# A change to a kernel

A Trainium2 kernel in raw Bass. Each change is traced through the code before it is run; then its result is given, and at the end why.

## The inputs

From the reference program:

~~~python
D_MODEL = 1024
BATCH = 1
SEQ = 1024
DEPTH = 2
GRID_W = 64
CTX_LEN = 256
N_MIXERS = 4
N_A = (DEPTH + 3) // N_MIXERS
N_B = (DEPTH + 2) // N_MIXERS
N_C = (DEPTH + 1) // N_MIXERS
N_D = DEPTH // N_MIXERS
EPS = 1e-6
ROPE_THETA = 10000.0
Q_BLOCK = 128
D_RNN = 1280
RG_BLOCKS = 8
RG_BW = D_RNN // RG_BLOCKS
RG_CONV = 4
RG_CONV_LEFT = 2
RG_C = 8.0
NA_HEADS = 16
NA_DH = D_MODEL // NA_HEADS
NA_KR = 8
NA_KC = 16
GQA_HEADS = 16
GQA_KV = 4
GQA_GROUP = GQA_HEADS // GQA_KV
GQA_DH = D_MODEL // GQA_HEADS
DIFF_HEADS = 8
DIFF_DH = D_MODEL // (2 * DIFF_HEADS)
D_FF = 2816
FFN_CONV = 3
kernel_name = 'hybrid_interleaved_diffusion_trunk'
_drawn_inputs = setup_inputs
def setup_inputs(seed: int = 0) -> dict:
    key = jax.random.key(seed)
    ks = iter(jax.random.split(key, 40))
    f32 = jnp.float32
    D = D_MODEL
    def nrm(shape, scale):
        return jax.random.normal(next(ks), shape, f32) * scale
    def gain(shape):
        return 1.0 + nrm(shape, 0.05)
    u = jax.random.uniform(next(ks), (N_A, 2, D_RNN), f32, 0.9, 0.999)
    return {
        'x': nrm((BATCH, SEQ, D), 1.0),
        'c': nrm((BATCH, D), 1.0),
        'ctx': nrm((BATCH, CTX_LEN, D), 1.0),
        'c_ctx': nrm((D,), 1.0),
        'mod_w': nrm((DEPTH, D, 6 * D), 0.5 * D ** -0.5),
        'mod_b': nrm((DEPTH, 6 * D), 0.02),
        'norm1_g': gain((DEPTH, D)),
        'norm2_g': gain((DEPTH, D)),
        'rg_w_in': nrm((N_A, D, 2 * D_RNN), D ** -0.5),
        'rg_conv_w': nrm((N_A, RG_CONV, D_RNN), RG_CONV ** -0.5),
        'rg_conv_b': nrm((N_A, D_RNN), 0.02),
        'rg_wa': nrm((N_A, 2, RG_BLOCKS, RG_BW, RG_BW), RG_BW ** -0.5),
        'rg_ba': nrm((N_A, 2, D_RNN), 0.02),
        'rg_wx': nrm((N_A, 2, RG_BLOCKS, RG_BW, RG_BW), RG_BW ** -0.5),
        'rg_bx': nrm((N_A, 2, D_RNN), 0.02),
        'rg_lam': jnp.log(u) - jnp.log1p(-u),
        'rg_w_out': nrm((N_A, D_RNN, D), D_RNN ** -0.5),
        'na_w_in': nrm((N_B, D, 3 * D), D ** -0.5),
        'na_rpb': nrm((N_B, NA_HEADS, 2 * NA_KR - 1, 2 * NA_KC - 1), 0.1),
        'na_w_out': nrm((N_B, D, D), D ** -0.5),
        'gqa_w_in': nrm((N_C, D, (GQA_HEADS + 2 * GQA_KV) * GQA_DH), D ** -0.5),
        'gqa_q_norm': gain((N_C, GQA_DH)),
        'gqa_k_norm': gain((N_C, GQA_DH)),
        'gqa_w_out': nrm((N_C, GQA_HEADS * GQA_DH, D), (GQA_HEADS * GQA_DH) ** -0.5),
        'diff_w_in': nrm((N_D, D, 3 * D), D ** -0.5),
        'diff_lq1': nrm((N_D, DIFF_DH), 0.1),
        'diff_lk1': nrm((N_D, DIFF_DH), 0.1),
        'diff_lq2': nrm((N_D, DIFF_DH), 0.1),
        'diff_lk2': nrm((N_D, DIFF_DH), 0.1),
        'diff_subln_g': gain((N_D, 2 * DIFF_DH)),
        'diff_w_out': nrm((N_D, D, D), D ** -0.5),
        'ffn_w_up': nrm((DEPTH, D, 2 * D_FF), D ** -0.5),
        'ffn_conv_w': nrm((DEPTH, FFN_CONV, 2 * D_FF), FFN_CONV ** -0.5),
        'ffn_conv_b': nrm((DEPTH, 2 * D_FF), 0.02),
        'ffn_w_down': nrm((DEPTH, D_FF, D), D_FF ** -0.5),
        'final_g': gain((D,)),
    }
def setup_inputs(seed=0):
    import zlib
    import numpy as np
    out = dict(_drawn_inputs(seed))
    spreads = {}
    factors = {'norm2_g': 2.751,
     'rg_conv_b': 2.989,
     'rg_ba': 31.759,
     'rg_bx': 8.0,
     'na_rpb': 41.196,
     'ffn_conv_b': 7.325}
    for name, (base, spread) in spreads.items():
        noise = np.random.default_rng([zlib.crc32(name.encode()), seed]).standard_normal(out[name].shape)
        drawn = base * np.exp(spread * noise) if base else spread * noise
        out[name] = jnp.asarray(drawn.astype(out[name].dtype))
    for name, factor in factors.items():
        out[name] = (out[name] * factor).astype(out[name].dtype)
    return out
~~~

## The kernel

This version passes the check below. Parts that the changes do not touch are left out, as marked.

~~~python
from contextlib import ExitStack
import concourse.bass as bass
from concourse import mybir
F32 = mybir.dt.float32
F32R = mybir.dt.float32r
ALU = mybir.AluOpType
ACT = mybir.ActivationFunctionType
AX_X = mybir.AxisListType.X
ds = bass.ds
P = 128
D = 1024
SEQ = 1024
CTX = 256
TOK = SEQ + CTX
KD = D // P
D_RNN = 1280
KR = D_RNN // P
# ... lines 18 to 26 left out
NA_KR, NA_KC = 8, 16
QC = 16
NCB = GW // QC
# ... lines 30 to 35 left out
BANK = 512
SLOT = 3 * BANK
# ... lines 38 to 40 left out
LAT = (0, SEQ)
CTXS = (SEQ, TOK)
# ... lines 43 to 57 left out
def prime(eng, *sems):
    for s, n in sems:
        eng.nop().then_inc(s, n)
# ... lines 61 to 65 left out
    def __init__(self, eng, sem, base=0):
        self.eng, self.sem, self.base, self.n = eng, sem, base, 0
# ... lines 68 to 83 left out
def build(nc, t, out):
# ... lines 85 to 89 left out
    def sem(name):
        phase_sems.append(nc.alloc_semaphore(name))
        return phase_sems[-1]
# ... lines 93 to 97 left out
    m.sem = sem
    m.xT = nc.dram_tensor("scratch_xT", [KD, P, TOK], F32).ap()
    m.yT = nc.dram_tensor("scratch_yT", [KR, P, TOK], F32).ap()
    m.biasT = nc.dram_tensor("scratch_bias", [HEADS, GW, 2 * NA_KR - 1, KC], F32).ap()
# ... lines 102 to 170 left out
    m.bias = w.put("bias", [P, 2, 2, 2, NCH * P])
# ... lines 172 to 262 left out
def vcol(m, name, i, n=1):
    at = VEC_AT[name] + i
    return m.vec[:, at:at + n]
def load_rows(sp, m, w_in, dst, kind, h, j, landed):
    base = (0 if kind == "g" else D_RNN) + HALF * P * h
    dst = dst.rearrange("p (k n) -> p k n", k=KD)
# ... lines 269 to 274 left out
def setup(nc, m):
    t, sem, ps = m.t, m.sem, m.ps
# ... lines 277 to 286 left out
    src = {"mod_b": t["mod_b"][0].rearrange("(n p) -> n p", p=P), "mod_b1": t["mod_b"][1].rearrange("(n p) -> n p", p=P),
# ... lines 288 to 325 left out
    with nc.Block() as block:
# ... lines 327 to 393 left out
        def _(act):
            for dst, a in lam_dmas:
                act.dma_start(dst, a).then_inc(first_in, 16)
            for i in range(NT):
                if i == X_VEC:
                    act.wait_ge(vec_T, 1)
                    nc.scalar.activation(m.vec[:, 0:P], ps[:, MISC:MISC + P], ACT.Copy).then_inc(vec_ready, 1)
                    act.wait_ge(vec_ready, 1)
                    for s, name in enumerate(("c", "c_ctx")):
                        nc.scalar.activation(m.ccol[:, :, s], vcol(m, name, 0, KD), ACT.Silu).then_inc(c_ready, 1)
# ... lines 404 to 407 left out
            nc.scalar.activation(m.root[:, :], m.root[:, :], ACT.Sqrt, bias=m.eps[:, :], scale=1.0 / D).then_inc(rooted, 1)
# ... lines 409 to 411 left out
            ao(nc.scalar.activation(m.lru[:, 0, :], m.lru[:, 0, :], ACT.Exp, scale=-1.0))
            for i, (c, n) in enumerate(chunks(TOK)):
                act.wait_ge(spread, i + 1)
                nc.scalar.activation(m.rstd1[:, c:c + n], ps[:, RSTD_BANK + c:RSTD_BANK + c + n], ACT.Copy).then_inc(rstd_ready, 1)
# ... lines 416 to 418 left out
            nc.scalar.activation(m.lru[:, 3, :], m.lru[:, 2, :], ACT.Tanh, scale=0.5).then_inc(act_ln, 1)
            act.wait_ge(vec_T, 2)
            nc.scalar.activation(m.vec[:, P:N_VEC], ps[:, VEC_BANK:VEC_BANK + N_VEC - P], ACT.Copy).then_inc(vec_ready, 1)
        @block.vector
        def _(dve):
# ... lines 424 to 446 left out
            nc.vector.tensor_scalar(m.lru[:, 4, :], vcol(m, "rg_bx", 0, 2 * KR), 0.5, None, ALU.mult)
# ... lines 448 to 450 left out
            for s in range(2):
                vo(nc.vector.scalar_tensor_tensor(out=m.gain[:, 0, 0, s, :], in0=m.mod[:, 0, s, KD:2 * KD], scalar=1.0,
                                                  in1=vcol(m, "norm1_g", 0, KD), op0=ALU.add, op1=ALU.mult))
def lru_constants(nc, m, dve, vo, a_order, lru_ready, act_ln):
    lam = vcol(m, "rg_lam", 0, 2 * KR)
# ... lines 456 to 460 left out
    vo(nc.vector.tensor_tensor(r[3], r[3], r[0], ALU.subtract))
    vo(nc.vector.reciprocal(r[1], r[1]))
    vo(nc.vector.tensor_tensor(r[3], r[3], r[1], ALU.mult))
    vo(nc.vector.tensor_tensor(r[2], r[2], r[3], ALU.subtract))
# ... lines 465 to 469 left out
    vo(nc.vector.tensor_scalar(r[3], vcol(m, "rg_ba", 0, 2 * KR), 0.5, None, ALU.mult))
class Pieces:
    BANKS = (7, 6, 5)
    def __init__(self, nc, m, tag, l, which, ntok, ztmp, pieces=None):
        self.nc, self.m, self.l, self.which, self.ntok, self.ztmp = nc, m, l, which, ntok, ztmp
# ... lines 475 to 478 left out
        self.scaled, self.high, self.low = [m.sem(f"{tag}_{n}") for n in ("scaled", "high", "low")]
        self.shift = None if which is None else 3 * which * KD
# ... lines 481 to 499 left out
    def root(self, act, c):
# ... lines 501 to 503 left out
        self.nc.scalar.activation(self.m.root[:, at // P:(at + n) // P], self.m.ps[:, b:b + n // P], ACT.Sqrt,
                                  bias=self.m.eps[:, :], scale=1.0 / D).then_inc(self.rooted, 1)
# ... lines 506 to 530 left out
    def place(self, q):
        c, k = divmod(q, KD)
        at, n = self.pieces[c]
        return c, k, at, n, 0 if at < SEQ else 1
    def z_high(self, act, q):
# ... lines 536 to 538 left out
        self.nc.scalar.activation(m.zH[:, k, at:at + n], self.ztmp[:, q % 2, 0:n], ACT.Identity,
                                  bias=m.mod[:, self.l, s, self.shift + k:self.shift + k + 1]).then_inc(self.high, 1)
    def z(self, dve, q):
        nc, m = self.nc, self.m
        if q < self.n * KD:
            c, k, at, n, s = self.place(q)
            dve.wait_ge(self.spread_done, c + 1)
            if q >= 2:
                dve.wait_ge(self.low, q - 1)
            nc.vector.scalar_tensor_tensor(out=self.ztmp[:, q % 2, 0:n], in0=m.res[:, k, at:at + n], scalar=m.gain[:, self.l, self.which, s, k:k + 1],
                                           in1=self.rstd(c), op0=ALU.mult, op1=ALU.mult).then_inc(self.scaled, 1)
        if q > 0:
            c, k, at, n, s = self.place(q - 1)
            dve.wait_ge(self.high, q)
            nc.vector.scalar_tensor_tensor(out=m.zL[:, k, at:at + n], in0=self.ztmp[:, (q - 1) % 2, 0:n],
                                           scalar=m.mod[:, self.l, s, self.shift + k:self.shift + k + 1],
                                           in1=m.zH[:, k, at:at + n].bitcast(F32), op0=ALU.add, op1=ALU.subtract).then_inc(self.low, 1)
    def wait_z(self, pe, c, k):
        pe.wait_ge(self.low, c * KD + k + 1)
# ... lines 558 to 570 left out
def taps(nc, dve, order, dst, src, ws, ntok):
    for shift, w in ws:
        for a, b in segs(ntok):
            lo, hi = max(a, a - shift), min(b, b - shift)
            order(nc.vector.scalar_tensor_tensor(out=dst[:, lo:hi], in0=src[:, lo + shift:hi + shift], scalar=w, in1=dst[:, lo:hi],
                                                 op0=ALU.mult, op1=ALU.add))
def rglru(nc, m, nxt):
    t, sem, ps = m.t, m.sem, m.ps
    raw_in = [sem(f"rg_raw_in{i}") for i in range(3)]
    z_mid_act, z_mid_dve, z_high, z_low, spilled = [sem("rg_" + n) for n in ("z_mid_act", "z_mid_dve", "z_high", "z_low", "spilled")]
    PIECES = chunks(TOK)
# ... lines 582 to 588 stand in the diff
    tanh_done, rest_done, whole_x, gated = [sem("rg_" + n) for n in ("tanh_done", "rest_done", "whole_x", "gated")]
    a_ready, t2_ready, root_ready = [sem("rg_" + n) for n in ("a_ready", "t2_ready", "root_ready")]
    dir_order, scans, summed, g_ready, y_ready, y_out = [sem("rg_" + n) for n in ("dir_order", "scans", "summed", "g_ready", "y_ready", "y_out")]
    mod_in, mod_used, mod_row, mod_T, mod_copied = [sem("rg_" + n) for n in ("mod_in", "mod_used", "mod_row", "mod_T", "mod_copied")]
    z_used, bias_made = sem("rg_z_used"), sem("rg_bias_made")
# ... lines 594 to 598 left out
    REM = HALF - 1
# ... lines 600 to 627 left out
    def raw_count(n):
        return 16 * sum(BLOCK_DMAS[q] for q in range(n % 3, n + 1, 3) if q >= MADE)
    def chain_at(h, b, d):
        return 2 * (HALF * h + b) + d
    def tile(h, j):
# ... lines 633 to 638 stand in the diff
        s = U[unit] % 2 * SLOT
        return ps[:, s:s + TOK]
    def xbuf(j):
        return m.xr[:, :] if j == REM else m.x[:, :]
    def xhigh(j):
        return m.xrH[:, :] if j == REM else m.xH[:, :]
    def xlow(j):
        return m.xrL[:, :] if j == REM else m.xL[:, :]
# ... lines 647 to 657 left out
    def sync(sp):
        for n, (kind, h, j) in enumerate(blocks):
            s = n % 3
            if n < MADE:
                continue
            if n == MADE + 1:
                for k in range(KD):
                    sp.dma_start(m.xT[k], m.res[:, k, :]).then_inc(spilled, 16)
            if n >= 3 + MADE:
                sp.wait_ge(w_ready, n - 2 - MADE)
            if kind in "xg":
                load_rows(sp, m, w_in, m.wraw[:, s, :], kind, h, j, raw_in[s])
            else:
# ... lines 671 to 673 left out
                for g, name in enumerate("ri"):
                    w = gate_w[name][:, NB * h + j].rearrange("d r c -> r d c")
                    for to, of in rows:
                        sp.dma_start(wide[to, g], w[of, :, 0:P]).then_inc(raw_in[s], 16)
                        sp.dma_start(narrow[to, g], w[of, :, P:RG_BW]).then_inc(raw_in[s], 16)
    def gpsimd(gp):
        def modulation(q):
            if q >= 2 * KD:
                return
            if q > 0:
# ... lines 684 to 690 stand in the diff
                gp.wait_ge(scans, 2 * HALF * h)
# ... lines 692 to 698 stand in the diff
                gp.wait_ge(y_ready, tile(h, b))
            nc.gpsimd.tensor_tensor(decay(b), xhigh(b).bitcast(F32), xlow(b).bitcast(F32), ALU.add).then_inc(whole_x, 1)
        def store(h, b):
# ... lines 702 to 708 left out
        def bias_rows(n):
            if n == 0:
                gp.wait_ge(bias_made, 16 * BLANKS)
            for q in range(8 * n, 8 * n + 8):
                first = min(max(q - NA_KC // 2, 0), GW - NA_KC)
                at = first - KC_AT[q // QC]
                gp.dma_start(m.biasT[:, q:q + 1, :, at:at + NA_KC].rearrange("h a r c -> h (a r) c"),
                             t["na_rpb"][0][:, :, first - q + NA_KC - 1:first - q + 2 * NA_KC - 1]).then_inc(bias_made, 16)
        modulation(0)
        gp.wait_ge(z_high, SECOND_AT + 3)
        first_low(gp, nc.gpsimd, 1, 0, KD, z_used)
        modulation(1)
        stack(0, 0)
        q = 2
        for h in range(2):
            for b in range(NB):
                whole(h, b)
# ... lines 726 to 745 left out
        gp.wait_ge(y_out, 16 * (KR - 2))
    def tensor(pe):
        def last_product(s, wH, wL):
            for k in range(KD):
# ... lines 750 to 753 left out
                ins.then_inc(z_used if k < KD - 1 else unit_done, 1)
        def first_pair():
            for c, u in ((0, 0), (0, 1), (1, 0), (2, 0), (1, 1), (2, 1)):
                at, n = PIECES[c]
                for k in range(KD):
                    if u == 0:
                        pe.wait_ge(z_low, split_count(c * KD + k))
# ... lines 761 to 766 stand in the diff
        def modulation(q):
            pe.wait_ge(mod_in, 16 * (q + 1))
            mod_step(nc, m, q % KD, m.modw).then_inc(mod_used, 1)
        first_pair()
        for u, unit in enumerate(units):
# ... lines 772 to 775 left out
            if u >= 2:
                pe.wait_ge(psum_free[s], u // 2)
            at = s * SLOT
            if kind in "xg":
                n = B[unit]
                pe.wait_ge(w_ready, n + 1 - MADE)
# ... lines 782 to 784 left out
                else:
                    product(nc, ps, s, TOK, lambda k: wH[:, k * P:(k + 1) * P], lambda k: wL[:, k * P:(k + 1) * P],
                            lambda k: m.zH[:, k, :], lambda k: m.zL[:, k, :], KD).then_inc(unit_done, 1)
            else:
# ... lines 789 to 795 stand in the diff
                    i = len(KINDS) if kind == "o" else KINDS.index(kind)
                    return w[:, i * P:i * P + P]
                for c, n in chunks(TOK):
                    for i, (w, x) in enumerate(((mH, m.xH), (mH, m.xL), (mL, m.xH), (st, m.xS[0:3 * RB, :]))):
# ... lines 800 to 810 left out
    def place(q):
        c, k = divmod(q, KD)
        at, n = PIECES[c]
        return k, at, n, 0 if at < SEQ else 1
# ... lines 815 to 826 left out
        dst = w[:, n, k0 * P:k1 * P]
        return dst.rearrange("p (k b c) -> p k b c", b=NB, c=RB) if n == 0 else dst.rearrange("p (k c) -> p k c", c=P)
    def first_high(act, n, k0, k1):
        nc.scalar.activation(first_split(m.wH, n, k0, k1), first_raw(n, k0, k1), ACT.Copy).then_inc(z_high, 1)
    def first_low(eng, ns, n, k0, k1, done):
        return ns.tensor_tensor(first_split(m.wL, n, k0, k1), first_raw(n, k0, k1), first_split(m.wH, n, k0, k1).bitcast(F32), ALU.subtract).then_inc(done, 1)
# ... lines 833 to 835 left out
    def z_mid(act, q):
        z, gain, shift = z_terms(q)
        nc.scalar.activation(z, z, ACT.Identity, scale=gain, bias=shift).then_inc(z_mid_act, 1)
    def z_mid_by_dve(dve, q):
        z, gain, shift = z_terms(q)
        if q < READY:
            nc.vector.tensor_scalar(z, z, gain, shift, ALU.mult, ALU.add).then_inc(z_mid_dve, 1)
# ... lines 843 to 846 left out
    def z_high_part(act, q):
        k, at, n, s = place(q)
        z, gain, shift = z_terms(q)
        if q >= READY:
            act.wait_ge(z_mid_dve, q - READY // 2 + 1)
            nc.scalar.activation(m.zH[:, k, at:at + n], z, ACT.Identity, bias=shift).then_inc(z_high, 1)
# ... lines 853 to 857 left out
        nc.scalar.activation(m.zH[:, k, at:at + n], z, ACT.Copy).then_inc(z_high, 1)
    def z_low_part(dve, q):
        k, at, n, s = place(q)
        z, gain, shift = z_terms(q)
        dve.wait_ge(z_high, high_count(q))
        if q < READY:
            nc.vector.tensor_tensor(m.zL[:, k, at:at + n], z, m.zH[:, k, at:at + n].bitcast(F32), ALU.subtract).then_inc(z_low, 1)
        else:
            nc.vector.scalar_tensor_tensor(out=m.zL[:, k, at:at + n], in0=z, scalar=shift, in1=m.zH[:, k, at:at + n].bitcast(F32),
                                           op0=ALU.add, op1=ALU.subtract).then_inc(z_low, 1)
    def scalar(act):
        def split(n):
            if n >= len(blocks):
                return
            act.wait_ge(raw_in[n % 3], raw_count(n))
            if n >= 3:
                act.wait_ge(unit_done, LAST_USE[n - 3] + 1)
            kind = blocks[n][0]
            if kind in "xg":
                nc.scalar.activation(m.wH[:, n % 3, :], m.wraw[:, n % 3, :], ACT.Copy).then_inc(w_high, 1)
            else:
                rows = P if kind == "main" else 3 * RB
                nc.scalar.activation(m.wH[0:rows, n % 3, 0:4 * RG_BW], m.wraw[0:rows, n % 3, 0:4 * RG_BW], ACT.Copy).then_inc(w_high, 1)
        def conv(h, j):
            act.wait_ge(unit_done, U[("x", h, j)] + 1)
            if j == REM and h > 0:
                act.wait_ge(whole_x, HALF * h)
            elif tile(h, j) > 0 and j < REM:
                prior = (h, j - 1) if j > 0 else (h - 1, NB - 1)
                act.wait_ge(unit_done, U[("o",) + prior] + 1)
                act.wait_ge(whole_x, HALF * prior[0] + prior[1] + 1)
            i = tile(h, j)
            nc.scalar.activation(xbuf(j), src_of(("x", h, j)), ACT.Identity, scale=vcol(m, "rg_conv_w", 2 * KR + i),
# ... lines 891 to 898 stand in the diff
                act.wait_ge(whole_x, tile(1, NB - 1) + 1)
            else:
                act.wait_ge(y_out, 16 * tile(h, j))
            nc.scalar.activation(gate_out(h, j), src_of(("g", h, j)), ACT.Gelu_apprx_tanh).then_inc(g_ready, 1)
            act.wait_ge(g_ready, gn(h, j) + 1)
            act.nop().then_inc(psum_free[U[("g", h, j)] % 2], 1)
            split(B[("g", h, j)] + 3)
        def gates(h, b):
            prior = (h, b - 1) if b > 0 else (h - 1, NB - 1)
            for n, kind in enumerate(GATES):
# ... lines 909 to 914 left out
                nc.scalar.activation(m.T[:, i, :], src_of((kind, h, b)), ACT.Tanh, scale=0.5,
                                     bias=lrucol(m, 4 if kind[0] == "i" else 3, KR * int(kind[1]) + tile(h, b))).then_inc(tanh_done, 1)
                act.wait_ge(tanh_done, 4 * (NB * h + b) + n + 1)
                act.nop().then_inc(psum_free[U[(kind, h, b)] % 2], 1)
        def rest(h, b):
# ... lines 920 to 922 left out
            split(B[("main", h, b)] + 3)
            src = src_of(("o", h, b))
            rows = slice(RB * b, RB * b + RB)
            for i, kind in enumerate(KINDS):
                nc.scalar.activation(m.RT[i][rows, :], src[RB * i:RB * i + RB, :], ACT.Tanh, scale=0.5,
                                     bias=lrucol(m, 4 if kind[0] == "i" else 3, KR * int(kind[1]) + tile(h, REM))[rows, :]).then_inc(rest_done, 1)
            act.wait_ge(rest_done, 4 * (NB * h + b) + 4)
            act.nop().then_inc(psum_free[U[("o", h, b)] % 2], 1)
            split(B[("stack", h, b)] + 3)
# ... lines 932 to 934 left out
        def decays(h, b, d):
            n = chain_at(h, b, d)
            i = KR * d + tile(h, b)
# ... lines 938 to 946 left out
            nc.scalar.activation(a, tr, ACT.Exp, scale=lrucol(m, 2, i), bias=lrucol(m, 2, i)).then_inc(a_ready, 1)
        def squares(h, b, d):
            n = chain_at(h, b, d)
            i = KR * d + tile(h, b)
            tr = gate_tile(b, KINDS[2 * d])
            act.wait_ge(a_ready, n + 1)
            nc.scalar.activation(tr, tr, ACT.Tanh, scale=lrucol(m, 0, i), bias=lrucol(m, 0, i)).then_inc(t2_ready, 1)
# ... lines 954 to 958 left out
        def last_high(j):
            act.wait_ge(y_product, 1 if j < REM else 2)
            act.wait_ge(scans, chain_at(1, NB - 1, 1) + 1 if j < REM else chain_at(1, REM, 0) + 1)
            nc.scalar.activation(m.yH8[:, :] if j < REM else m.yH9[:, :], gate_out(1, j), ACT.Copy).then_inc(y_high, 1)
# ... lines 963 to 968 left out
        for q in range(0, READY, 2):
# ... lines 970 to 975 left out
            z_high_part(act, q + 1)
            if q == NQ // 2:
                split(MADE)
# ... lines 979 to 988 stand in the diff
                exponents(h, b, 0)
                root(h, b, 0)
                rest(h, b)
# ... lines 992 to 996 left out
                if b + 1 < NB:
                    conv(h, b + 1)
                    root(h, b, 1)
                    high(h, b + 1)
                    gelu(h, b)
                elif h == 0:
                    conv(1, REM)
# ... lines 1004 to 1006 left out
                    high(1, REM)
# ... lines 1008 to 1010 left out
                    conv(1, 0)
                    high(1, 0)
                    gelu(0, REM)
                else:
# ... lines 1015 to 1020 left out
                    nxt.high(act, 0)
                    nxt.high(act, 1)
                    gelu(1, b)
                    nxt.high(act, 2)
# ... lines 1025 to 1029 left out
                    for k in range(3, KD):
                        nxt.high(act, k)
                    last_high(b)
                    last_high(REM)
    def vector(dve):
        to = Order(dve, taps_order)
        do = Order(dve, dir_order)
        def split(n):
            if n >= len(blocks):
                return
            s = n % 3
            dve.wait_ge(w_high, n + 1 - MADE)
            kind = blocks[n][0]
            if kind in "xg":
                nc.vector.tensor_tensor(m.wL[:, s, :], m.wraw[:, s, :], m.wH[:, s, :].bitcast(F32), ALU.subtract).then_inc(w_ready, 1)
            elif kind == "main":
                nc.vector.tensor_tensor(m.wL[:, s, 0:4 * RG_BW], m.wraw[:, s, 0:4 * RG_BW], m.wH[:, s, 0:4 * RG_BW].bitcast(F32), ALU.subtract).then_inc(w_ready, 1)
            else:
                part = slice(2 * RB, 3 * RB)
                nc.vector.tensor_tensor(m.wH[part, s, 0:4 * RG_BW], m.wraw[part, s, 0:4 * RG_BW], m.wH[part, s, 0:4 * RG_BW].bitcast(F32),
                                        ALU.subtract).then_inc(w_ready, 1)
# ... lines 1051 to 1065 stand in the diff
                dve.wait_ge(rest_done, 4 * NB * (h + 1))
            else:
                dve.wait_ge(tanh_done, 4 * (NB * h + b) + d + 1)
# ... lines 1069 to 1074 left out
        def scan(h, b, d):
# ... lines 1076 to 1078 left out
            if d == 0:
                do(nc.vector.tensor_tensor_scan(out=tr[:, SEQ:TOK], data0=a[:, SEQ:TOK], data1=ti[:, SEQ:TOK],
                                                initial=0.0, op0=ALU.mult, op1=ALU.add))
                nc.vector.tensor_tensor_scan(out=tr[:, 0:SEQ], data0=a[:, 0:SEQ], data1=ti[:, 0:SEQ],
# ... lines 1083 to 1089 left out
        def output(h, b):
# ... lines 1091 to 1094 left out
            split(B[("g", h, b)] + 3)
        def last_low(j):
            dve.wait_ge(y_high, 1 if j < REM else 2)
            nc.vector.tensor_tensor(m.yL8[:, :] if j < REM else m.yL9[:, :], gate_out(1, j),
                                    (m.yH8 if j < REM else m.yH9)[:, :].bitcast(F32), ALU.subtract).then_inc(last_y, 1)
# ... lines 1100 to 1108 left out
        first_low(dve, nc.vector, 0, *FIRST_PARTS[0], z_low)
# ... lines 1110 to 1112 left out
        first_low(dve, nc.vector, 0, *FIRST_PARTS[1], z_low)
        for q in range(0, READY, 2):
# ... lines 1115 to 1119 left out
            if q == NQ // 2:
                split(MADE)
        z_mid_by_dve(dve, READY)
        for q in range(READY, NQ):
# ... lines 1124 to 1133 stand in the diff
                gate_x(h, b, 1)
                prepare(h, b, 0)
                scan(h, b, 0)
                split(B[("main", h, b)] + 3)
                split(B[("stack", h, b)] + 3)
# ... lines 1139 to 1141 left out
                if b + 1 < NB:
                    conv(h, b + 1)
                    prepare(h, b, 1)
                    low(h, b + 1)
# ... lines 1146 to 1148 left out
                elif h == 0:
# ... lines 1150 to 1152 left out
                    conv(1, REM)
# ... lines 1154 to 1158 left out
                    low(1, REM)
# ... lines 1160 to 1164 left out
                    conv(1, 0)
                    low(1, 0)
                    output(0, REM)
                else:
# ... lines 1169 to 1171 left out
                    nxt.low(dve, 0)
                    nxt.low(dve, 1)
                    nxt.low(dve, 2)
# ... lines 1175 to 1179 left out
                    nxt.low(dve, 3)
                    prepare(1, REM, 0)
                    scan(1, REM, 0)
                    nxt.low(dve, 4)
                    output(1, b)
                    nxt.low(dve, 5)
                    prepare(1, REM, 1)
                    scan(1, REM, 1)
                    nxt.low(dve, 6)
                    last_low(b)
                    nxt.low(dve, 7)
# ... lines 1191 to 1194 left out
        for s in range(2):
            nc.vector.scalar_tensor_tensor(out=m.gain[:, 0, 1, s, :], in0=m.mod[:, 0, s, 4 * KD:5 * KD], scalar=1.0,
                                           in1=vcol(m, "norm2_g", 0, KD), op0=ALU.add, op1=ALU.mult).then_inc(mod_copied, 1)
            nc.vector.tensor_scalar(m.gate[:, s, :], m.mod[:, 0, s, 2 * KD:3 * KD], 0.5, None, ALU.mult).then_inc(mod_copied, 1)
        dve.wait_ge(mod_copied, 8)
    part.z_used, part.psum_free, part.unit_done, part.y_out, part.w_ready = z_used, psum_free, unit_done, y_out, w_ready
    part.mod_used, part.mod_copied = mod_used, mod_copied
    part.blocks, part.free_counts, part.whole_x, part.last_y = len(blocks) - MADE, (len(units) + 1) // 2, whole_x, last_y
    part.last_units = U[("o", 1, NB - 1)], U[("g", 1, NB - 1)], U[("g", 1, REM)]
    part.bias_made, part.z_used_early = bias_made, EARLY
# ... lines 1205 to 1208 left out
def rg_out(nc, m, norm, nxt):
    sem, ps = m.sem, m.ps
    K = KR
# ... lines 1212 to 1215 left out
    w_high, w_ready, unit_done = sem("p0_w_high"), sem("p0_w_ready"), sem("p0_unit_done")
# ... lines 1217 to 1223 left out
    part.w_ready, part.unit_done, part.piece_done = w_ready, unit_done, piece_done
# ... lines 1225 to 1236 left out
    def bank_at(mt, c):
        if SLOT_OF[mt] is not None:
            return SLOT_OF[mt] * SLOT + c
        return 5 * BANK + BANK // 2 if c == SEQ else MISC + c
    def load_w(sp, mt):
        cols = slice(mt * P, (mt + 1) * P)
        dst = oraw(mt)
# ... lines 1244 to 1258 left out
    def sync(sp):
# ... lines 1260 to 1267 left out
        for k in range(KD):
            if k < KD - 1:
                sp.wait_ge(rg.z_used, rg.z_used_early + k + 1)
# ... lines 1271 to 1285 left out
    def w_high_of(act, mt):
# ... lines 1287 to 1290 left out
        elif mt == 1:
            act.wait_ge(rg.unit_done, rg.last_units[0] + 1)
            act.wait_ge(rg.whole_x, KR)
# ... lines 1294 to 1297 left out
        nc.scalar.activation(oH(mt), oraw(mt), ACT.Copy).then_inc(w_high, 1)
    def w_low_of(dve, mt):
        dve.wait_ge(w_high, (2, 1)[mt] if mt < 2 else mt + 1)
        nc.vector.tensor_tensor(oL(mt), oraw(mt), oH(mt).bitcast(F32), ALU.subtract).then_inc(w_ready, 1)
    def high(act, k):
        act.wait_ge(y_in[k], 16)
        nc.scalar.activation(yH(k), m.zLraw[:, k, :], ACT.Copy).then_inc(y_high, 1)
    def low(dve, k):
        dve.wait_ge(y_high, k + 1)
        nc.vector.tensor_tensor(yL(k), m.zLraw[:, k, :], yH(k).bitcast(F32), ALU.subtract).then_inc(y_low, 1)
# ... lines 1308 to 1349 left out
    def tensor(pe):
# ... lines 1351 to 1364 left out
        for k in range(K + 2):
            for mt, lag in enumerate((0, 0, 2)):
                if not 0 <= k - lag < K:
                    continue
                if k == lag:
                    if mt < 2:
                        pe.wait_ge(part.prev.psum_free[mt], part.prev.free_counts)
# ... lines 1372 to 1444 left out
    part.w_high, part.w_low, part.high, part.low = w_high_of, w_low_of, high, low
    part.sync, part.scalar, part.gpsimd, part.tensor, part.vector = sync, scalar, gpsimd, tensor, vector
    return part
def project(nc, m, l, w, K, ntok, norm, nxt):
    sem, ps = m.sem, m.ps
# ... lines 1450 to 1452 left out
    w_high, w_ready, unit_done = sem(tag + "w_high"), sem(tag + "w_ready"), sem(tag + "unit_done")
    psum_free = [sem(tag + "psum_free0"), sem(tag + "psum_free1")]
# ... lines 1455 to 1461 left out
    part.w_ready, part.unit_done, part.piece_done = w_ready, unit_done, piece_done
# ... lines 1463 to 1488 left out
    def scalar(act):
        def high(mt):
            act.wait_ge(w_raw[mt % 2], 16 * ((mt + 1) // 2))
            if mt >= 2:
                act.wait_ge(unit_done, mt - 1)
            nc.scalar.activation(m.wH[:, place(mt), :], m.wraw[:, place(mt), :], ACT.Copy).then_inc(w_high, 1)
        def square(mt):
            act.wait_ge(psum_free[mt % 2], mt // 2 + 1)
# ... lines 1497 to 1507 left out
        for k, at in LATE:
            nc.scalar.activation(yH(k)[:, at:at + BANK], yraw(k, at), ACT.Copy).then_inc(y_high, 1)
# ... lines 1510 to 1530 left out
    def tensor(pe):
# ... lines 1532 to 1537 left out
        for mt in range(FIRST):
            s = mt % 2
            pe.wait_ge(w_ready, mt + 1)
            if mt >= 2:
                pe.wait_ge(psum_free[s], mt // 2)
# ... lines 1543 to 1548 left out
        for c, (at, n) in enumerate(norm.pieces):
            for mt in (FIRST, LAST):
                s = mt % 2
                if c == 0:
                    pe.wait_ge(w_ready, mt + 1)
                    pe.wait_ge(psum_free[s], mt // 2)
# ... lines 1555 to 1561 left out
    def vector(dve):
        def w_low(mt):
            dve.wait_ge(w_high, mt + 1)
            nc.vector.tensor_tensor(m.wL[:, place(mt), :], m.wraw[:, place(mt), :], m.wH[:, place(mt), :].bitcast(F32), ALU.subtract).then_inc(w_ready, 1)
        def gate(g, mt):
            return m.mod[:, l, g, 2 * KD + mt:2 * KD + mt + 1]
        def add(mt):
# ... lines 1569 to 1574 left out
            ins.then_inc(psum_free[s], 1)
# ... lines 1576 to 1584 left out
        for x, (k, at) in enumerate(LATE):
            dve.wait_ge(y_high, x + 1)
            nc.vector.tensor_tensor(yL(k)[:, at:at + BANK], yraw(k, at), yH(k)[:, at:at + BANK].bitcast(F32), ALU.subtract).then_inc(y_ready, 1)
# ... lines 1588 to 1604 left out
def ffn(nc, m, l, ntok, norm, tail, nxt):
    t, sem, ps = m.t, m.sem, m.ps
# ... lines 1607 to 1611 left out
    unit_done, psum_free = sem(tag + "unit_done"), [sem(tag + "psum_free0"), sem(tag + "psum_free1")]
# ... lines 1613 to 1616 left out
    part.w_ready, part.unit_done, part.item_done, part.item_added = w_ready, unit_done, item_done, item_added
# ... lines 1618 to 1653 left out
        before = 2 if s == 0 else 1
# ... lines 1655 to 1698 left out
    def tensor(pe):
# ... lines 1700 to 1737 left out
        def group(part_, i, b0, u0, first):
# ... lines 1739 to 1747 left out
            for kind, j in part_[k:]:
                if kind != "d":
                    s = u % 2
                    pe.wait_ge(psum_free[s], free(first, i, u))
# ... lines 1752 to 1769 left out
                else:
                    pe.wait_ge(w_ready, b0 + k + 2)
                    pe.wait_ge(h_ready, 2 * i)
                    for mt in range(KD):
# ... lines 1774 to 1778 left out
                        pe.wait_ge(psum_free[s], free(first, i, u))
# ... lines 1780 to 1794 left out
        def item(c, mt):
            j = KD * c + mt
            at, n = tail.pieces[c]
            if j < 6:
                pe.wait_ge(psum_free[j // 3], free(False, NG, j // 3))
# ... lines 1800 to 1830 left out
    def early_scalar(act, k):
# ... lines 1832 to 1834 left out
        nc.scalar.activation(m.wH[:, place(k), :], m.wraw[:, place(k), :], ACT.Copy).then_inc(w_high, 1)
    def scalar(act):
        def split(first, i, u0, k, n=1):
            for k in range(k, k + n):
                s = slot(first, k)
                act.wait_ge(raw_in[s], raw_count(first, i, k))
                if first and k < 3:
                    act.wait_ge(part.prev.piece_done, part.prev.w_free[k])
                else:
                    act.wait_ge(unit_done, u0 + (k - 2 if first else [1, 9, 9, 10, 11, 12][k - 3]))
                nc.scalar.activation(m.wH[:, place(s), :], m.wraw[:, place(s), :], ACT.Copy).then_inc(w_high, 1)
# ... lines 1846 to 1855 left out
        def group(part_, i, b0, u0, first):
# ... lines 1857 to 1859 left out
            for kind, j in part_:
                if kind != "d":
                    src = ps[:, (u % 2) * SLOT:(u % 2) * SLOT + ntok]
# ... lines 1863 to 1884 left out
        def last_unit(src, done, col):
            def high(n, at, end):
                act.wait_ge(h_full, KF + n)
                nc.scalar.activation(m.hH[:, 1, at:end], m.V[:, at:end], ACT.Copy).then_inc(h_high, 1)
# ... lines 1889 to 1938 left out
    def vector(dve):
        def split(first, i, b0, k, n=1):
            for k in range(k, k + n):
                s = slot(first, k)
                dve.wait_ge(w_high, b0 + k + 1)
                nc.vector.tensor_tensor(m.wL[:, place(s), :], m.wraw[:, place(s), :], m.wH[:, place(s), :].bitcast(F32), ALU.subtract).then_inc(w_ready, 1)
# ... lines 1945 to 1962 left out
        def group(part_, i, b0, u0, first):
# ... lines 1964 to 1967 left out
            for kind, j in part_:
                s = u % 2
                if kind != "d":
                    src = ps[:, s * SLOT:s * SLOT + ntok]
# ... lines 1972 to 2015 left out
        def last_unit(order, src, done, col, slot):
# ... lines 2017 to 2021 left out
            def low(at, end):
                dve.wait_ge(h_high, KF - 1 + full)
                return nc.vector.tensor_tensor(m.hL[:, 1, at:end], m.V[:, at:end], m.hH[:, 1, at:end].bitcast(F32), ALU.subtract)
# ... lines 2025 to 2044 left out
        def taps_by_bank(order, dst, col):
            for c, n in banks:
                for shift, w in ((-1, fcol(m, l, 0, col)), (1, fcol(m, l, 2, col))):
                    seg = 0 if c < SEQ else SEQ
                    end = min(SEQ, ntok) if c < SEQ else ntok
                    lo, hi = max(seg, c - shift), min(end, c + n - shift)
# ... lines 2051 to 2108 left out
def attention(nc, m, norm):
    t, sem, ps = m.t, m.sem, m.ps
# ... lines 2111 to 2135 left out
    MAIN = BANK // P
    T_BANK = [4, 5]
    REST_AT = 6 * BANK
# ... lines 2139 to 2152 left out
    ROUND_BLOCKS = [range(2, 6), range(6, 14), range(14, 18)]
# ... lines 2154 to 2159 left out
        i, it = divmod(g, NR)
# ... lines 2161 to 2181 left out
    def sync(sp):
        def raw(n):
# ... lines 2184 to 2190 left out
            if n in ROUND_BLOCKS[0] or n in ROUND_BLOCKS[2]:
                hf = 0 if n in ROUND_BLOCKS[0] else 1
                k = 2 * (n - ROUND_BLOCKS[2 * hf][0])
                src, dst = w_in[:, k:k + 2, 2 * D + hf * BANK:2 * D + (hf + 1) * BANK], dst.rearrange("p (k n) -> p k n", k=2)
            elif n in ROUND_BLOCKS[1]:
                src = w_in[:, n - ROUND_BLOCKS[1][0], 2 * D:3 * D]
            else:
                j, q = (0, n) if n < 2 else ((n - N_FIRST) // 2 + 1, n % 2)
                at = P * j + (0 if q else D)
                src, dst = w_in[:, :, at:at + P], dst.rearrange("p (k n) -> p k n", k=KD)
            sp.dma_start(dst, src).then_inc(raw_in[n % 2], 16)
        def bias(s, halves=(0, 1)):
# ... lines 2203 to 2205 left out
            for h in halves:
                if s >= 2:
                    sp.wait_ge(s_biased, 4 * (s - 2) + 2 * (h + 1))
                for q in range(QR):
# ... lines 2210 to 2212 left out
                    src = m.biasT[2 * i:2 * i + 2, QC * cb:QC * cb + QC, dr:dr + NA_KR, :].rearrange("h q r c -> q h (r c)")
# ... lines 2214 to 2311 left out
    def gpsimd(gp):
        def scale(g):
# ... lines 2314 to 2338 left out
    def tensor(pe):
# ... lines 2340 to 2362 left out
        def transpose(g, hd, c):
            at, n = chunk_list(g % 2)[c]
            to = T_BANK[hd] * BANK + c * P if c < MAIN else REST_AT + hd * P
# ... lines 2366 to 2482 left out
    def split(act, n):
        if n >= BLOCKS:
            return
        act.wait_ge(raw_in[n % 2], 16 * (n // 2 + 1))
        if n == 0:
            act.wait_ge(part.prev.unit_done, LAST_UNIT)
        elif n < 3:
            act.wait_ge(part.prev.item_done, 3 * KD)
        else:
            block_done(act, n - 3)
        nc.scalar.activation(m.wH[:, place(n % 3), :], m.wraw[:, place(n % 2), :], ACT.Copy).then_inc(w_high, 1)
    def early_scalar(act):
        split(act, 0)
    def piece(j, p):
        kind, at, n, b = FIRST_PIECES[p] if j == 0 else (*PIECES[p], FILL_BANK)
        high, low = ((m.kH, m.kL) if kind == "k" else (m.qH, m.qL))
        high, low, src = high[j % 2][:, at:at + n], low[j % 2][:, at:at + n], ps[:, b * BANK:b * BANK + n]
        if kind == "q":
            high, low = [x.rearrange("p (b r c) -> p r b c", b=NCB, c=QC) for x in (high, low)]
            src = src.rearrange("p (r b c) -> p r b c", b=NCB, c=QC)
        return kind, high, low, src
    def scalar(act):
# ... lines 2505 to 2514 left out
        def high(j, p):
            kind, dst, _, src = piece(j, p)
            act.wait_ge(kq_done, PER * j + p + 1)
            if (j, p) == (1, 0):
                act.wait_ge(v_out, 16 * len(ITEMS))
            nc.scalar.activation(dst, src, ACT.Copy, scale=SCALE if kind == "k" else 1.0).then_inc(kq_high, 1)
# ... lines 2521 to 2572 left out
    def vector(dve):
# ... lines 2574 to 2602 left out
        def low(j, p):
            kind, high, dst, src = piece(j, p)
            dve.wait_ge(kq_high, PER * j + p + 1)
            if kind == "k":
                nc.vector.scalar_tensor_tensor(out=dst, in0=src, scalar=SCALE, in1=high.bitcast(F32), op0=ALU.mult, op1=ALU.subtract).then_inc(kq_low, 1)
            else:
                nc.vector.tensor_tensor(dst, src, high.bitcast(F32), ALU.subtract).then_inc(kq_low, 1)
# ... lines 2610 to 2648 left out
def final(nc, m, norm):
# ... lines 2650 to 2653 left out
    T_BANK = (3, 5)
# ... lines 2655 to 2709 left out
    def by_scalar(act, step):
        def out(i):
            dst, src, _ = half(i, 1)
# ... lines 2713 to 2730 left out
    def by_vector(dve, step):
        def out(i, hf):
            dst, src, gain = half(i, hf)
# ... lines 2734 to 2759 left out
    def by_gpsimd(gp, step):
        def scale(i):
# ... lines 2762 to 2800 left out
~~~

## The check

Each version is built for the chip and then run in the instruction-level simulator with its race detector on. The run must end, and the outputs must be finite and agree with the reference within bounds. A version can fail by a data race, a semaphore race, a deadlock, NaN or inf, wrong values, a read of memory that it has not written, or a refusal by the build. The simulator fills memory that was never written with NaN and refuses most reads of bytes that still belong to an earlier tile.

## Change 1, to the kernel above

~~~diff
--- before.py
+++ after.py
@@ -582,7 +582,8 @@
     NQ = len(PIECES) * KD
     MADE = 2
     BLANKS = HEADS * GW // P
-    EARLY = 1
+    EARLY = 3
+    CUT = BANK - 2
     w_high, w_ready = sem("rg_w_high"), sem("rg_w_ready")
     unit_done, psum_free = sem("rg_unit_done"), [sem("rg_psum_free0"), sem("rg_psum_free1")]
     x_mid, taps_order, x_conv, x_high, x_ready, stack_in = [sem("rg_" + n) for n in ("x_mid", "taps_order", "x_conv", "x_high", "x_ready", "stack_in")]
@@ -633,6 +634,8 @@
         return HALF * h + j
     def xn(h, j):
         return X_ORDER.index((h, j))
+    def made(h, j):
+        return xn(h, j) + 2
     def gn(h, j):
         return G_ORDER.index((h, j))
     def src_of(unit):
@@ -684,7 +687,7 @@
                 gp.wait_ge(mod_used, q)
             gp.dma_start(m.modw[:, :], mod_w[q % KD * P:(q % KD + 1) * P, MODG + q // KD * MODG:MODG + (q // KD + 1) * MODG]).then_inc(mod_in, 16)
         def stack(h, b):
-            gp.wait_ge(x_ready, xn(h, REM) + 1)
+            gp.wait_ge(x_ready, made(h, REM))
             if b > 0:
                 gp.wait_ge(unit_done, U[("o", h, b - 1)] + 1)
             elif h > 0:
@@ -692,7 +695,7 @@
             for i, part in enumerate((m.xrH, m.xrL, m.xrH)):
                 gp.dma_start(m.xS[RB * i:RB * i + RB, :], part[RB * b:RB * b + RB, :]).then_inc(stack_in, 16)
         def whole(h, b):
-            gp.wait_ge(x_ready, xn(h, b) + 1)
+            gp.wait_ge(x_ready, made(h, b))
             if b == REM:
                 gp.wait_ge(unit_done, U[("o", h, NB - 1)] + 1)
             elif tile(h, b) > 0:
@@ -761,6 +764,8 @@
                     elif c == 0 and k == 0:
                         pe.wait_ge(z_used, 1)
                     ins = piece_steps(nc, m, 3 * u, c, at, n, k, m.wH[:, u, :], m.wL[:, u, :])
+                if c == 0:
+                    ins.then_inc(z_used, 1)
                 if c == len(PIECES) - 1:
                     ins.then_inc(unit_done, 1)
                     modulation(u)
@@ -789,7 +794,7 @@
                 n = B[("main", h, j)]
                 if kind == GATES[0]:
                     pe.wait_ge(w_ready, n + 2 - MADE)
-                    pe.wait_ge(x_ready, xn(h, j) + 1)
+                    pe.wait_ge(x_ready, made(h, j))
                     pe.wait_ge(stack_in, 48 * (NB * h + j + 1))
                 mH, mL, st = m.wH[:, n % 3, 0:4 * RG_BW], m.wL[:, n % 3, 0:4 * RG_BW], m.wH[0:3 * RB, (n + 1) % 3, 0:4 * RG_BW]
                 def cols(w):
@@ -891,8 +896,13 @@
                                  bias=vcol(m, "rg_conv_b", i)).then_inc(x_mid, 1)
             split(B[("x", h, j)] + 3)
         def high(h, j):
-            act.wait_ge(x_conv, xn(h, j) + 1)
+            act.wait_ge(x_conv, made(h, j))
             nc.scalar.activation(xhigh(j), xbuf(j), ACT.Copy).then_inc(x_high, 1)
+        def part_mid(j, a, b):
+            nc.scalar.activation(xbuf(j)[:, a:b], src_of(("x", 0, j))[:, a:b], ACT.Identity, scale=vcol(m, "rg_conv_w", 2 * KR + j),
+                                 bias=vcol(m, "rg_conv_b", j)).then_inc(x_mid, 1)
+        def part_high(j, a, b):
+            nc.scalar.activation(xhigh(j)[:, a:b], xbuf(j)[:, a:b], ACT.Copy).then_inc(x_high, 1)
         def gelu(h, j):
             act.wait_ge(unit_done, U[("g", h, j)] + 1)
             if (h, j) == (1, REM):
@@ -979,10 +989,22 @@
         for q in range(READY, NQ):
             z_high_part(act, q)
         act.wait_ge(spilled, 16 * KD)
-        conv(0, REM)
-        high(0, REM)
-        conv(0, 0)
-        high(0, 0)
+        act.wait_ge(z_used, 2)
+        part_mid(REM, 0, BANK)
+        act.wait_ge(z_used, 3)
+        part_mid(0, 0, BANK)
+        act.wait_ge(unit_done, 1)
+        part_mid(REM, BANK, TOK)
+        split(MADE + 1)
+        act.wait_ge(x_conv, 1)
+        part_high(0, 0, CUT)
+        act.wait_ge(x_conv, 2)
+        part_high(REM, 0, TOK)
+        act.wait_ge(unit_done, 2)
+        part_mid(0, BANK, TOK)
+        act.wait_ge(x_conv, 3)
+        part_high(0, CUT, TOK)
+        split(MADE + 2)
         for h in range(2):
             for b in range(NB):
                 gates(h, b)
@@ -1051,15 +1073,26 @@
         def conv(h, j):
             u = U[("x", h, j)]
             i = tile(h, j)
-            dve.wait_ge(x_mid, xn(h, j) + 1)
+            dve.wait_ge(x_mid, xn(h, j) + 3)
             taps(nc, dve, to, xbuf(j), src_of(("x", h, j)), [(-2, vcol(m, "rg_conv_w", i)), (-1, vcol(m, "rg_conv_w", KR + i)),
                                                              (1, vcol(m, "rg_conv_w", 3 * KR + i))], TOK)
             dve.nop().then_inc(psum_free[u % 2], 1)
             dve.nop().then_inc(x_conv, 1)
             split(B[("x", h, j)] + 3)
         def low(h, j):
-            dve.wait_ge(x_high, xn(h, j) + 1)
+            dve.wait_ge(x_high, made(h, j))
             nc.vector.tensor_tensor(xlow(j), xbuf(j), xhigh(j).bitcast(F32), ALU.subtract).then_inc(x_ready, 1)
+        def part_taps(j, spans):
+            dst, src = xbuf(j), src_of(("x", 0, j))
+            for shift, k in ((-2, 0), (-1, 1), (1, 3)):
+                for a, b in spans:
+                    whole_a, whole_b = LAT if a < SEQ else CTXS
+                    lo, hi = max(a, whole_a - shift), min(b, whole_b - shift)
+                    to(nc.vector.scalar_tensor_tensor(out=dst[:, lo:hi], in0=src[:, lo + shift:hi + shift], scalar=vcol(m, "rg_conv_w", k * KR + j),
+                                                      in1=dst[:, lo:hi], op0=ALU.mult, op1=ALU.add))
+        def part_low(j, a, b, n):
+            dve.wait_ge(x_high, n)
+            nc.vector.tensor_tensor(xlow(j)[:, a:b], xbuf(j)[:, a:b], xhigh(j)[:, a:b].bitcast(F32), ALU.subtract).then_inc(x_ready, 1)
         def gate_x(h, b, d):
             ti = gate_tile(b, KINDS[2 * d + 1])
             if b == REM:
@@ -1124,10 +1157,24 @@
             if q + 1 < NQ:
                 z_mid_by_dve(dve, q + 1)
             z_low_part(dve, q)
-        conv(0, REM)
-        low(0, REM)
-        conv(0, 0)
-        low(0, 0)
+        dve.wait_ge(x_mid, 1)
+        part_taps(REM, ((0, CUT),))
+        dve.wait_ge(x_mid, 2)
+        part_taps(0, ((0, CUT),))
+        dve.nop().then_inc(x_conv, 1)
+        dve.wait_ge(x_mid, 3)
+        part_taps(REM, ((CUT, SEQ), CTXS))
+        dve.nop().then_inc(psum_free[0], 1)
+        dve.nop().then_inc(x_conv, 1)
+        split(MADE + 1)
+        part_low(0, 0, CUT, 1)
+        part_low(REM, 0, TOK, 2)
+        dve.wait_ge(x_mid, 4)
+        part_taps(0, ((CUT, SEQ), CTXS))
+        dve.nop().then_inc(psum_free[1], 1)
+        dve.nop().then_inc(x_conv, 1)
+        part_low(0, CUT, TOK, 3)
+        split(MADE + 2)
         for h in range(2):
             for b in range(NB):
                 gate_x(h, b, 0)
~~~

### Trace

1. The diff, hunk by hunk.
- Constants: `EARLY` 1→3, new `CUT = BANK - 2` = 510.
- `made(h, j) = xn + 2`.
- gpsimd `stack` and `whole`: thresholds on `x_ready` become `made`.
- `first_pair` on PE: each c = 0 pass now adds 1 to `z_used`.
- PE main unit: `x_ready` threshold becomes `made`.
- ACT: `high` waits `made` on `x_conv`; new `part_mid` and `part_high` touch PSUM slots 0 and 1, `xbuf`, `xhigh`, `x_mid` and `x_high`.
- ACT main sequence: two convs split in pieces, with waits on `z_used` 2 and 3, `unit_done` 1 and 2, and `x_conv` 1, 2 and 3.
- DVE: `conv` waits `xn + 3` on `x_mid`, `low` waits `made`; new `part_taps` and `part_low`.
- DVE main sequence: matching pieces, nops on `psum_free[0/1]` and `x_conv`, splits 3 and 4.

2. Counts on the x semaphores. ACT adds to `x_mid` four times: REM [0,512), tile 0 [0,512), REM rest, tile 0 rest. The next conv (xn = 2) makes it 5, and DVE waits `xn + 3` = 5. `x_conv` receives three increments, then the fourth from xn = 2, where `made` = 4. `x_high` receives three (tile 0 to CUT, REM whole, tile 0 rest). `x_ready` receives three in the same order. `made(0, REM)` = 2 is the REM low, and `made(0, 0)` = 3 is the last piece of tile 0, given that `X_ORDER` starts REM, 0, as the removed calls did. The last trip keeps the same offset. These close.

3. Do the taps at the cut read only written PSUM? Slot 0 is banks 0-2, slot 1 banks 3-5. Span (0, 510): shift -2 gives lo = 2, hi = 510, source 0..507; shift -1 gives lo = 1, source 0..508; shift +1 gives lo = 0, source 1..510. All lie in columns 0..511, which the c = 0 pass made. The second span (510, 1024) with shift +1 has hi = min(1024, 1023) = 1023; CTXS with shift -2 starts at 1026. Every element gets the three taps in the old order -2, -1, +1. `part_mid` wrote `xbuf` [0,512) before, so elements 510 and 511 have their seed. It closes.

4. Can PSUM banks collide? PE order is (0,0), (0,1), (1,0), (2,0), (1,1), (2,1). ACT reads bank 0 after PE's first c = 0 pass while PE writes bank 3. It reads bank 3 after `z_used` 3, while PE writes banks 1 and 2. DVE taps bank 0 after `x_mid` 1, while ACT may read bank 3. DVE taps bank 3 after `x_mid` 2, while ACT reads banks 1 and 2 of slot 0 after `unit_done` 1. DVE's second REM piece reads from column 508, bank 0 onward, after `x_mid` 3. ACT then reads banks 4 and 5 after `unit_done` 2. Different banks each time, provided each wait means what it is meant to mean.

5. Splits. Block 3 needs slot 0 after `LAST_USE[0]` = unit 0; `split(MADE + 1)` stands after `unit_done` 1. Block 4 follows after `unit_done` 2. ACT and DVE split in the order 3, 4. ACT's `x_conv` waits 1, 2, 3 need DVE's nops, which need only `x_mid` 1-2, then 3, then 4. DVE's `part_low(0, 0, CUT, 1)` and `part_low(REM, 0, TOK, 2)` precede its wait on `x_mid` 4; ACT issues both highs before the fourth mid, and none of them waits on those lows. No cycle.

6. Who adds to `z_used`, and which waits read it? Pool: `gp.wait_ge(z_high, SECOND_AT + 3)`, then `first_low(gp, nc.gpsimd, 1, 0, KD, z_used)`, which writes `m.wL` slot 1. PE: formerly only `last_product`, after PE had passed `pe.wait_ge(z_used, 1)`. Now `if c == 0: ins.then_inc(z_used, 1)` fires for u = 0 and again for u = 1.
Trip c = 0, u = 0: PE waits on `z_low` for each k, with no wait on `z_used`. At k = 7 the last product adds 1.
Trip c = 0, u = 1, k = 0: `pe.wait_ge(z_used, 1)` is meant to say that Pool's low half of the second weight block is in `m.wL[:, 1, :]`.
If Pool is late, `z_used` goes 0→1 by PE's own pass, the wait passes, and PE reads `wL` slot 1 unwritten or half written.

7. Does anything order Pool's increment before PE's first? PE's u = 0 pass depends on `z_low`, which is raised by DVE's `first_low` of block 0 and by `z_low_part`. Those printed lines wait on `z_high`, an ACT semaphore, or use DVE's own work. Pool waits on ACT's `z_high` as well, but nothing printed waits for Pool in return before `z_used`. The two increments hang from a common ancestor and are not ordered with each other. Parts of the ACT and DVE preludes are left out, so a hidden wait cannot be read off; the wait on `z_used` 1 itself is the printed means of learning about Pool. The Trainium skill's overview says that engines run in parallel and synchronise only through semaphores, so Pool's early start is timing, not order. It does not close.

8. ACT's waits on the same semaphore. `act.wait_ge(z_used, 2)` can be met by Pool + PE first pass, or by PE first + PE second pass. Both include PE's first pass, so the bank 0 read is sound. `act.wait_ge(z_used, 3)` needs all three, which is sound. The value 2 still has two possible makers. `EARLY = 3` matches the total of three before `last_product`, so the later thresholds `z_used_early + k + 1` are right in sum.

9. Earlier write of `xbuf`. Formerly the first conv followed `unit_done` 1, which implied every `z_low`. Now ACT writes `xr` and `x` after only the c = 0 pass, while DVE may still run `z_low_part` for q = 22 and 23. Whether `m.x` or `m.xr` shares bytes with the z workspace is in the left-out layout and `z_terms`. `act.wait_ge(spilled, 16 * KD)` covers the spill only. This remains open and carries less weight.

10. Operands. The new ACT and DVE instructions have the same forms, dtypes and memories as the unsplit ones. The nops after taps rest on `Order`, whose body is left out; the old conv has the same pairing of `to(...)` then nop. Nothing there points to a build refusal.

11. Weighing. Counts, taps, banks and splits close. The fault is the shared semaphore: PE's wait for value 1 can be met by Pool's `first_low` or by PE's own c = 0 pass, with no printed order between them. That is present whichever arrives first. Its consequence, a read of `wL` slot 1 unordered with Pool's write, is a data race. The forecast is a semaphore race on `rg_z_used`, with a data race second.

Verdict before the run: it fails with a semaphore race (chance of passing: 9 in 100).

### Result

The version failed with a semaphore race.

~~~text
SemaphoreRace: PE (I-2470) waits for semaphore $250 rg_z_used >= 1, which can be met by Pool (I-1900) (incremented it to 1) and also by PE (I-2468) (incremented it to 2): on hardware the wait may pass after either.
~~~

## Trying a fix

Steps 6 and 7 found it: Pool's I-1900 is `first_low`, PE's I-2468 the first c = 0 pass, I-2470 the wait for 1 on `rg_z_used`. PE's increment must follow that wait; moving the wait before it supplies this without another semaphore or count.

~~~diff
--- before.py
+++ after.py
@@ -762,5 +762,5 @@
                     if u == 0:
                         pe.wait_ge(z_low, split_count(c * KD + k))
-                    elif c == 0 and k == 0:
+                    if u == 0 and c == 0 and k == KD - 1:
                         pe.wait_ge(z_used, 1)
                     ins = piece_steps(nc, m, 3 * u, c, at, n, k, m.wH[:, u, :], m.wL[:, u, :])
~~~

PE now learns of Pool's increment before adding its own, so 1, 2 and 3 have one maker each, and `EARLY = 3` still holds. Pool waits on `z_high`, which likely never waits for PE, so no cycle is expected. The remaining risk is step 9: the two early `part_mid` calls may write bytes that `z_low_part` still reads, if the left-out layout shares them. Chance of passing: 71 in 100.

The patched version passed the check.

The run confirms the patch: with PE's wait for 1 placed before the k = 7 product of the first pass, the check passes (the patched version was not run on a chip). It cures the fault and keeps `EARLY = 3`, `CUT` and the split convolution. It gives up the overlap of that one product with a late Pool. "Must follow that wait" was too strict: PE's increment would also be safe if something else ordered it after Pool's. The forecast's "likely never waits for PE" and its step 9 risk guessed at left-out lines; the pass does not prove the layout.

## Why change 1 failed

The rule, from the message: a wait must not be meetable by either of two unordered increments. An increment that the wait did not count is safe when it is ordered after the wait, or after the increments that the wait counted; PE's first increment was ordered after neither. Before the change PE's other increments of `z_used` came from `last_product`, which PE reaches after passing its wait for 1.

A chip can be harmed (not run): with Pool late, PE reads `m.wL[:, 1, :]` before Pool has finished it, giving wrong values.

The trace in hindsight. The forecast was right. Step 6 decided it, by listing who adds to `z_used`, and step 7 found no order between the two increments. Step 3 has one false phrase, "Every element gets the three taps": shift -2 starts at lo = 2 and shift -1 at lo = 1, so elements 0 and 1 miss taps, 1023 misses shift +1, and 1024, 1025 and 1279 miss taps likewise, as in the old `taps` if the left-out `segs` cuts at `SEQ`. Its cut arithmetic holds. Step 5's "need only" is too strong: DVE's third nop on `x_conv` also follows `split(MADE + 1)`, which waits on `w_high`; ACT issues its own `split(MADE + 1)` before its waits on `x_conv`, so this makes no cycle. Step 8's count of three before `last_product` is right, and the patched version keeps it. Steps 2, 5, 7 and 9 leaned partly on left-out lines (`X_ORDER`, `LAST_USE`, the preludes, the layout). The patched version keeps step 9's early `xbuf` write, and the simulator raised nothing there; that says nothing certain of the chip.

To carry over. When a change adds an increment to a semaphore that another producer already raises, list every wait on it and ask whether the new increment is ordered after the wait or after the increments that the wait counts. If it is ordered after neither, and the wait does not need all of the increments, it could stand in for the other producer's in meeting the wait. Raising later thresholds, as `EARLY` did, does not mend the earlier wait.
